# A change to a kernel

A Trainium2 kernel in Tile. Each change is traced through the code before it is run; then its result is given, and at the end why.

## The reference

~~~python
import numpy as np
def setup_inputs():
    batch, seq_len, vocab = 8, 1024, 8192
    logits = np.random.randn(batch, seq_len, vocab).astype(np.float32)
    labels = np.random.randint(0, vocab, (batch, seq_len)).astype(np.int32)
    return {
        "logits": logits,
        "labels": labels,
    }
def reference(logits: np.ndarray, labels: np.ndarray) -> np.ndarray:
    logits_max = np.max(logits, axis=-1, keepdims=True)
    exp_logits = np.exp(logits - logits_max)
    softmax = exp_logits / np.sum(exp_logits, axis=-1, keepdims=True)
    batch, seq_len, vocab = logits.shape
    one_hot = np.zeros_like(logits)
    batch_idx = np.arange(batch)[:, None]
    seq_idx = np.arange(seq_len)[None, :]
    one_hot[batch_idx, seq_idx, labels] = 1.0
    return (softmax - one_hot).astype(np.float32)
import numpy as _np_drawn
_drawn = setup_inputs
def setup_inputs():
    _np_drawn.random.seed(115843249)
    return _drawn()
~~~

## The kernel

This version passes the check below.

~~~python
from contextlib import ExitStack
import concourse.bass as bass
import concourse.tile as tile
from concourse import mybir
from concourse._compat import with_exitstack
P = 128
G = 2
SLOTS = 3
LOADS = "sssrrwwwwwwwwwwwwwwwwwwwwwwwwrrr"
STORES = "rrwrwrwrwrwrwrwrwrwrwrwrwrrrrrrr"
ORDER = "rrbbbbbbbbbbbbbbbbbbbbbbbrrrrrrr"
@with_exitstack
def kernel_body(
    ctx: ExitStack,
    tc: tile.TileContext,
    logits: bass.AP,
    labels: bass.AP,
    out: bass.AP,
):
    nc = tc.nc
    fp32 = mybir.dt.float32
    i32 = mybir.dt.int32
    i16 = mybir.dt.int16
    u8 = mybir.dt.uint8
    bf16 = mybir.dt.bfloat16
    Act = mybir.ActivationFunctionType
    Alu = mybir.AluOpType
    x_nv = logits.flatten_outer_dims()
    o_nv = out.flatten_outer_dims()
    N, V = x_nv.shape
    T = N // P
    B = T // G
    W = V // 4
    lab_bp = labels.rearrange("a b -> (a b)").rearrange("(b q) -> b q", q=G * P)
    x_b = x_nv.rearrange("(b p j) v -> b p j v", p=P, j=G)
    o_b = o_nv.rearrange("(b p j) v -> b p j v", p=P, j=G)
    const = ctx.enter_context(tc.tile_pool(name="const", bufs=1))
    psum = ctx.enter_context(tc.tile_pool(name="psum", bufs=1, space=bass.MemoryType.PSUM))
    X = const.tile([P, SLOTS, G, V], fp32)
    lab_raw = const.tile([B, G * P], labels.dtype)
    lab_f = const.tile([B, G, P], fp32)
    ident = const.tile([B, B], fp32)
    lab = const.tile([P, G, B], i32)
    part = const.tile([P, G, B], i32)
    word = const.tile([P, G, B], fp32)
    unit = const.tile([P, G, B], fp32)
    minus = const.tile([P, G, B], fp32)
    count16 = const.tile([P, W], i16)
    away = const.tile([P, W], bf16)
    m, s, r = (const.tile([P, T], fp32, name=n) for n in ("m", "s", "r"))
    hot = psum.tile([P, G, W], i32)
    lab_ps = hot[:, 0, :].bitcast(fp32)[:, :T].rearrange("p (j b) -> p j b", j=G)
    with tc.tile_critical():
        sem = tc.alloc_semaphore
        got = [[sem(f"got{i}{q}") for q in range(4)] for i in range(SLOTS)]
        put = [[sem(f"put{i}{q}") for q in range(4)] for i in range(SLOTS)]
        lab_got, dve, act, pe, pool = (sem(n) for n in ("lab_got", "dve", "act", "pe", "pool"))
        count = {}
        def run(engine, waits, counter, method, **operands):
            waits = list(dict.fromkeys(waits))
            for w in waits[:-1]:
                engine.wait_ge(*w)
            instruction = getattr(engine, method)(**operands)
            for w in waits[-1:]:
                instruction._wait_ge(*w)
            step = 16 if method == "dma_start" else 1
            instruction.then_inc(counter, step)
            count[counter.name] = count.get(counter.name, 0) + step
            return counter, count[counter.name]
        every, rows = slice(0, P), slice(0, G)
        one = [slice(j, j + 1) for j in range(G)]
        halves = [slice(i, P, 2) for i in range(2)]
        quarters = [slice(i, P, 4) for i in range(4)]
        PIECES = {
            "r": [(every, js) for js in one],
            "s": [(ps, js) for js in one for ps in halves],
            "w": [(every, rows)],
            "h": [(ps, rows) for ps in halves],
            "q": [(ps, rows) for ps in quarters],
        }
        def meets(a, b):
            sets = [[set(range(*d.indices(n))) for d, n in zip(p, (P, G))] for p in (a, b)]
            return all(x & y for x, y in zip(*sets))
        loaded, stored = {}, {}
        maxed, summed, marked, finished, freed = {}, {}, {}, {}, {}
        def load(b):
            loaded[b] = []
            before = stored.get(b - SLOTS, [])
            for q, piece in enumerate(PIECES[LOADS[b]]):
                ps, js = piece
                free = [w for other, w in before if meets(piece, other)]
                queue = nc.scalar if LOADS[b] == "s" and ps == halves[1] else nc.sync
                w = run(
                    queue, free, got[b % SLOTS][q], "dma_start",
                    out=X[ps, b % SLOTS, js, :], in_=x_b[b, ps, js, :],
                )
                loaded[b].append((piece, w))
        def store(t):
            b, j = divmod(t, G)
            stored.setdefault(b, [])
            for q, piece in enumerate(PIECES[STORES[b]]):
                ps, js = piece
                if js.stop != j + 1:
                    continue
                w = run(
                    nc.scalar, [finished[t]], put[b % SLOTS][q], "dma_start",
                    out=o_b[b, ps, js, :], in_=X[ps, b % SLOTS, js, :],
                )
                stored[b].append((piece, w))
        def row(t):
            return X[:, t // G % SLOTS, t % G, :]
        def at(tile_, t):
            return tile_[:, t % G, t // G : t // G + 1]
        def row_max(t):
            b, j = divmod(t, G)
            arrived = {w[0].name: w for piece, w in loaded[b] if meets(piece, (every, one[j]))}
            maxed[t] = run(
                nc.vector, arrived.values(), dve, "tensor_reduce",
                out=m[:, t : t + 1], in_=row(t), axis=mybir.AxisListType.X, op=Alu.max, negate=True,
            )
        def exponentials(t):
            w = run(
                nc.scalar, [maxed[t]], act, "activation",
                out=row(t), in_=row(t), func=Act.Exp, bias=m[:, t : t + 1], scale=1.0,
                accum_out=s[:, t : t + 1],
            )
            summed[t] = w
        def mark(t):
            if t >= T:
                return
            w = run(
                nc.scalar, ([made] if t < G else [freed[t - G]]) + ([marked[t - 1]] if t else []), act, "activation",
                out=away[:], in_=count16[:], func=Act.Abs, bias=at(word, t), scale=1.0,
            )
            marked[t] = run(
                nc.scalar, [w], act, "activation",
                out=hot[:, t % G, :], in_=away[:], func=Act.Relu, bias=at(unit, t), scale=at(minus, t),
            )
        def finish(t, n=1):
            w = run(nc.vector, [summed[t]], dve, "reciprocal", out=r[:, t : t + 1], in_=s[:, t : t + 1])
            bytes_ = hot[:, t % G, :].bitcast(u8)
            for i in range(n):
                c = slice(i * V // n, (i + 1) * V // n)
                last = run(
                    nc.vector, [marked[t], w] if i == 0 else [], dve, "scalar_tensor_tensor",
                    out=row(t)[:, c], in0=row(t)[:, c], scalar=r[:, t : t + 1], in1=bytes_[:, c],
                    op0=Alu.mult, op1=Alu.subtract,
                )
            finished[t] = freed[t] = last
        w_raw = run(nc.scalar, [], lab_got, "dma_start", out=lab_raw[:], in_=lab_bp)
        for b in range(SLOTS):
            load(b)
        w = run(nc.gpsimd, [], pool, "memset", ap=ident[:], constant=0.0)
        w_ident = run(
            nc.gpsimd, [w], pool, "affine_select",
            out=ident[:], in_=ident[:], compare_op=Alu.not_equal, fill=1.0,
            base=0, pattern=[[-1, B]], channel_multiplier=1,
        )
        w_made = run(
            nc.gpsimd, [], pool, "iota", out=count16[:], pattern=[[1, W]], base=0, channel_multiplier=0
        )
        step = mybir.dt.size(labels.dtype) // 4
        lab32 = lab_raw[:].bitcast(i32).rearrange("b (p j s) -> b j p s", j=G, s=step)
        w_lab = run(nc.vector, [w_raw], dve, "tensor_copy", out=lab_f[:], in_=lab32[:, :, :, 0])
        for j in range(G):
            w = run(
                nc.tensor, [w_ident, w_lab], pe, "transpose",
                out=lab_ps[:, j, :], in_=lab_f[:, j, :], identity=ident[:],
            )
        w = run(nc.vector, [w], dve, "tensor_copy", out=lab[:], in_=lab_ps)
        w = run(
            nc.vector, [w], dve, "tensor_scalar",
            out=part[:], in0=lab[:], scalar1=2, scalar2=None, op0=Alu.arith_shift_right,
        )
        w_word = run(
            nc.vector, [w], dve, "tensor_scalar",
            out=word[:], in0=part[:], scalar1=-1.0, scalar2=None, op0=Alu.mult,
        )
        w = run(
            nc.vector, [w_word], dve, "tensor_scalar",
            out=lab[:], in0=lab[:], scalar1=3, scalar2=None, op0=Alu.bitwise_and,
        )
        w = run(
            nc.vector, [w], dve, "tensor_copy", out=minus[:], in_=lab[:]
        )
        powers = [256.0**k for k in range(4)]
        w = run(
            nc.vector, [w], dve, "tensor_scalar",
            out=unit[:], in0=minus[:], scalar1=0.0, scalar2=powers[0], op0=Alu.is_equal, op1=Alu.mult,
        )
        for k in (1, 2, 3):
            w = run(
                nc.vector, [w], dve, "tensor_scalar",
                out=part[:].bitcast(fp32), in0=minus[:], scalar1=float(k),
                scalar2=powers[k], op0=Alu.is_equal, op1=Alu.mult,
            )
            w = run(
                nc.vector, [w], dve, "tensor_tensor",
                out=unit[:], in0=unit[:], in1=part[:].bitcast(fp32), op=Alu.add,
            )
        made_dve = run(
            nc.vector, [w], dve, "tensor_scalar",
            out=minus[:], in0=unit[:], scalar1=-1.0, scalar2=None, op0=Alu.mult,
        )
        nc.scalar.wait_ge(*w_made)
        made = made_dve
        row_max(0)
        exponentials(0)
        mark(0)
        mark(1)
        for b in range(B):
            t0, t1 = b * G, b * G + 1
            nxt = t1 + 1
            if ORDER[b] == "b":
                if t0 not in maxed:
                    row_max(t0)
                    exponentials(t0)
                row_max(t1)
                exponentials(t1)
                finish(t0)
                store(t0)
                mark(t0 + G)
                finish(t1)
                store(t1)
                mark(t1 + G)
                if b + SLOTS < B:
                    load(b + SLOTS)
                continue
            if t0 not in maxed:
                row_max(t0)
                exponentials(t0)
            row_max(t1)
            finish(t0)
            exponentials(t1)
            store(t0)
            mark(t0 + G)
            ahead = nxt < T and ORDER[b + 1] == "r"
            if ahead:
                row_max(nxt)
            finish(t1, 1 if t1 + 1 < T else 2)
            if ahead:
                exponentials(nxt)
            store(t1)
            mark(t1 + G)
            if b + SLOTS < B:
                load(b + SLOTS)
        for b in range(B - SLOTS, B):
            for _, w in stored[b]:
                nc.scalar.wait_ge(*w)
_INS = ['logits', 'labels']
_OUTS = [((8, 1024, 8192), 'float32')]
def kernel(**inputs):
    import numpy as _np
    import concourse.bacc as _bacc
    import concourse.tile as _tile
    from concourse import mybir as _mybir
    from concourse.bass_utils import run_bass_kernel_spmd as _run
    nc = _bacc.Bacc("TRN2", target_bir_lowering=False, num_devices=1)
    arrays, args = {}, []
    for name in _INS:
        a = _np.ascontiguousarray(inputs[name])
        if a.dtype.kind in "iu":
            a = a.astype(_np.int64)
        arrays[f"in_{name}_dram"] = a
        args.append(nc.dram_tensor(f"in_{name}_dram", a.shape, _mybir.dt.from_np(a.dtype), kind="ExternalInput").ap())
    for i, (shape, dtype) in enumerate(_OUTS):
        dt = _mybir.dt.from_np(_np.dtype(dtype))
        args.append(nc.dram_tensor(f"out_{i}_dram", shape, dt, kind="ExternalOutput").ap())
    with _tile.TileContext(nc) as tc:
        kernel_body(tc, *args)
    r = _run(nc, [arrays], core_ids=[0])
    got = tuple(r.results[0][f"out_{i}_dram"] for i in range(len(_OUTS)))
    return got[0]
~~~

## The check

Each version is built for the chip and then run in the instruction-level simulator with its race detector on. The run must end, and the outputs must be finite and agree with the reference within bounds. A version can fail by a data race, a semaphore race, a deadlock, NaN or inf, wrong values, a read of memory that it has not written, or a refusal by the build. The simulator fills memory that was never written with NaN and refuses most reads of bytes that still belong to an earlier tile. Tile gives a tile its slot at its first write; tiles of one tag take their slots in the order in which the code first writes them, while other ready work may be reordered; a deadlock over slots is found when the kernel is built. The race detector takes semaphore waits and drains, with what follows from them, as order. Queue order serves between TensorE's matmuls and transposes, except in the row-tile case below; on another engine it does not order a compute instruction's write after an earlier compute instruction's read, whatever the distance. It also counts as data races, when nothing orders them, two engines on one PSUM bank and 32-partition quadrant, reads included; two matmuls from different row tiles of one tiling mode into one bank and quadrant; and two Pool instructions in which different Q7 cores both read or both write the same 16 partitions, the cores being counted from each operand's start partition. A wait on an engine's compute instruction covers its earlier compute instructions. Most reads of SBUF or PSUM bytes last written under another tensor's name are refused, padding included.

## Change 1, to the kernel above

~~~diff
--- before.py
+++ after.py
@@ -30,7 +30,9 @@
     N, V = x_nv.shape
     T = N // P
     B = T // G
-    W = V // 4
+    C = 1664
+    D = V - C
+    W = D // 4
     lab_bp = labels.rearrange("a b -> (a b)").rearrange("(b q) -> b q", q=G * P)
     x_b = x_nv.rearrange("(b p j) v -> b p j v", p=P, j=G)
     o_b = o_nv.rearrange("(b p j) v -> b p j v", p=P, j=G)
@@ -45,7 +47,9 @@
     word = const.tile([P, G, B], fp32)
     unit = const.tile([P, G, B], fp32)
     minus = const.tile([P, G, B], fp32)
-    count16 = const.tile([P, W], i16)
+    count16 = const.tile([P, max(C, W)], i16)
+    flag = const.tile([P, C], bf16)
+    tail = const.tile([P, G, B], fp32)
     away = const.tile([P, W], bf16)
     m, s, r = (const.tile([P, T], fp32, name=n) for n in ("m", "s", "r"))
     hot = psum.tile([P, G, W], i32)
@@ -82,7 +86,7 @@
             sets = [[set(range(*d.indices(n))) for d, n in zip(p, (P, G))] for p in (a, b)]
             return all(x & y for x, y in zip(*sets))
         loaded, stored = {}, {}
-        maxed, summed, marked, finished, freed = {}, {}, {}, {}, {}
+        maxed, summed, inverse, marked, finished, flagged, trimmed, freed = ({} for _ in range(8))
         def load(b):
             loaded[b] = []
             before = stored.get(b - SLOTS, [])
@@ -103,7 +107,7 @@
                 if js.stop != j + 1:
                     continue
                 w = run(
-                    nc.scalar, [finished[t]], put[b % SLOTS][q], "dma_start",
+                    nc.scalar, [finished[t], trimmed[t]], put[b % SLOTS][q], "dma_start",
                     out=o_b[b, ps, js, :], in_=X[ps, b % SLOTS, js, :],
                 )
                 stored[b].append((piece, w))
@@ -130,7 +134,7 @@
                 return
             w = run(
                 nc.scalar, ([made] if t < G else [freed[t - G]]) + ([marked[t - 1]] if t else []), act, "activation",
-                out=away[:], in_=count16[:], func=Act.Abs, bias=at(word, t), scale=1.0,
+                out=away[:], in_=count16[:, :W], func=Act.Abs, bias=at(word, t), scale=1.0,
             )
             marked[t] = run(
                 nc.scalar, [w], act, "activation",
@@ -138,15 +142,33 @@
             )
         def finish(t, n=1):
             w = run(nc.vector, [summed[t]], dve, "reciprocal", out=r[:, t : t + 1], in_=s[:, t : t + 1])
+            inverse[t] = w
             bytes_ = hot[:, t % G, :].bitcast(u8)
             for i in range(n):
-                c = slice(i * V // n, (i + 1) * V // n)
+                c = slice(i * D // n, (i + 1) * D // n)
                 last = run(
                     nc.vector, [marked[t], w] if i == 0 else [], dve, "scalar_tensor_tensor",
                     out=row(t)[:, c], in0=row(t)[:, c], scalar=r[:, t : t + 1], in1=bytes_[:, c],
                     op0=Alu.mult, op1=Alu.subtract,
                 )
             finished[t] = freed[t] = last
+        def scale_tail(t):
+            w = run(
+                nc.scalar, [inverse[t]], act, "activation",
+                out=row(t)[:, D:], in_=row(t)[:, D:], func=Act.Copy, bias=0.0, scale=r[:, t : t + 1],
+            )
+            trimmed[t] = run(
+                nc.gpsimd, [w, flagged[t]], pool, "tensor_tensor",
+                out=row(t)[:, D:], in0=row(t)[:, D:], in1=flag[:], op=Alu.subtract,
+            )
+            flag_tail(t + 1)
+        def flag_tail(t):
+            if t >= T:
+                return
+            flagged[t] = run(
+                nc.gpsimd, [trimmed[t - 1] if t else made], pool, "tensor_scalar",
+                out=flag[:], in0=count16[:, :C], scalar1=at(tail, t), scalar2=None, op0=Alu.is_equal,
+            )
         w_raw = run(nc.scalar, [], lab_got, "dma_start", out=lab_raw[:], in_=lab_bp)
         for b in range(SLOTS):
             load(b)
@@ -157,7 +179,7 @@
             base=0, pattern=[[-1, B]], channel_multiplier=1,
         )
         w_made = run(
-            nc.gpsimd, [], pool, "iota", out=count16[:], pattern=[[1, W]], base=0, channel_multiplier=0
+            nc.gpsimd, [], pool, "iota", out=count16[:], pattern=[[1, max(C, W)]], base=0, channel_multiplier=0
         )
         step = mybir.dt.size(labels.dtype) // 4
         lab32 = lab_raw[:].bitcast(i32).rearrange("b (p j s) -> b j p s", j=G, s=step)
@@ -172,6 +194,10 @@
             nc.vector, [w], dve, "tensor_scalar",
             out=part[:], in0=lab[:], scalar1=2, scalar2=None, op0=Alu.arith_shift_right,
         )
+        w = run(
+            nc.vector, [w], dve, "tensor_scalar",
+            out=tail[:], in0=lab[:], scalar1=-float(D), scalar2=None, op0=Alu.add,
+        )
         w_word = run(
             nc.vector, [w], dve, "tensor_scalar",
             out=word[:], in0=part[:], scalar1=-1.0, scalar2=None, op0=Alu.mult,
@@ -206,6 +232,7 @@
         made = made_dve
         row_max(0)
         exponentials(0)
+        flag_tail(0)
         mark(0)
         mark(1)
         for b in range(B):
@@ -218,9 +245,11 @@
                 row_max(t1)
                 exponentials(t1)
                 finish(t0)
+                scale_tail(t0)
                 store(t0)
+                finish(t1)
+                scale_tail(t1)
                 mark(t0 + G)
-                finish(t1)
                 store(t1)
                 mark(t1 + G)
                 if b + SLOTS < B:
@@ -232,6 +261,7 @@
             row_max(t1)
             finish(t0)
             exponentials(t1)
+            scale_tail(t0)
             store(t0)
             mark(t0 + G)
             ahead = nxt < T and ORDER[b + 1] == "r"
@@ -240,6 +270,7 @@
             finish(t1, 1 if t1 + 1 < T else 2)
             if ahead:
                 exponentials(nxt)
+            scale_tail(t1)
             store(t1)
             mark(t1 + G)
             if b + SLOTS < B:
~~~

### Trace

1. The diff in order.
 - Shapes: `C = 1664`, `D = 6528`, `W = D // 4 = 1632` (was 2048). This resizes `away` and the PSUM tile `hot = psum.tile([P, G, W], i32)`.
 - `count16` becomes `max(C, W) = 1664` wide; new SBUF tiles are `flag` [P, 1664] bf16 and `tail` [P, G, B] fp32.
 - New dicts `inverse`, `flagged`, `trimmed`.
 - `store` also waits `trimmed[t]` (semaphore `pool`).
 - `mark` reads `count16[:, :W]`.
 - `finish` records `inverse[t]` and covers columns 0..D only.
 - New `scale_tail` (ScalarE, then Pool) and `flag_tail` (Pool) work on columns D..V.
 - `iota` is widened; a `tail` instruction is added on VectorE.
 - `flag_tail(0)` is added in the prologue.
 - The loop gains `scale_tail` calls; in the "b" arm `finish(t1)` moves ahead of `mark(t0 + G)`.

2. SBUF space, in bytes per partition. X takes 3·2·8192·4 = 196608. `lab_raw` (int64) takes 2048, `lab_f` 1024, `ident` 128. `lab`, `part`, `word`, `unit`, `minus` and `tail` take 6·256 = 1536. `count16` is 3328, `flag` 3328, `away` 3264, and m, s, r 768. The sum is 212032, against about 208 KiB. It fits with about 800 bytes to spare, and every size is a multiple of 32.

3. PSUM layout of `hot`. One row is 1632·4 = 6528 bytes, and a bank is 2048 bytes. The tile is 13056 bytes and starts on a bank boundary. `hot[:, 0, :]` covers bytes 0..6527, so banks 0, 1, 2 and the part of bank 3 from 6144 to 6527. `hot[:, 1, :]` covers 6528..13055, so the rest of bank 3 and banks 4, 5 and 6. With W = 2048 each row was 8192 bytes, exactly four banks, and the rows shared none. Now bank 3 holds the end of row 0 and the start of row 1, on all four quadrants.

4. Does anything order a ScalarE write of one `hot` row against a VectorE read of the other? First trip: the prologue issues `mark(0)` and then `mark(1)` on ScalarE. The Relu of `mark(1)` writes `hot[:, 1, :]`. Then, at b = 0 with ORDER "r", VectorE runs `row_max(1)` and `finish(0)`. Its `scalar_tensor_tensor` reads `hot[:, 0, :]` and waits `[marked[t], w]`, that is `marked[0]` and the reciprocal, which waits `summed[0]`. On `act` the counts are: `exponentials(0)` 1, `mark(0)` 2 and 3, `mark(1)` 4 and 5. So `finish(0)` needs act ≥ 3, while the bank-3 write of `mark(1)` is instruction 5. In the other direction, `mark(1)` waits `made` and `marked[0]`, nothing of `finish(0)`. `row_max(1)` waits only for DMA semaphores. The two accesses are unordered on bank 3.

5. The same question for later trips. In the "r" arm at b = 0, `mark(2)` writes row 0 after `freed[0]` and `marked[1]`. `finish(1)` reads row 1 after `marked[1]` and `summed[1]`. ScalarE's preceding `scale_tail(0)` waits `inverse[0]`, and `store(0)` waits `finished[0]` and `trimmed[0]`; none needs `finish(1)`. This pair is unordered also.

6. A middle trip in the "b" arm, b = 10, t0 = 20, t1 = 21. Does placing `finish(t1)` and `scale_tail(t1)` before `mark(22)` close it? `scale_tail(21)` waits `inverse[21]`, which is the reciprocal issued just before the `scalar_tensor_tensor`, not that instruction itself. `mark(22)` waits `freed[20]`. So its Relu write into bank 3 can run beside the read of row 1 by `finish(21)`. The move in program order places the two calls on different engines and adds no wait. The last such pair, `mark(62)` against `finish(61)` in the "r" arm, behaves as in step 5.

7. What the rule says of it: the Trainium skill's PSUM page states that any two of TensorE, ScalarE and VectorE on one bank and 32-partition quadrant collide, even at disjoint columns of that bank. The check counts that as a data race, so disjoint bytes in bank 3 are no defence.

8. `flag_tail(0)` reads `count16` on Pool after `iota` wrote it. Its wait is `made`, a `dve` value. The vector chain hangs on `w_lab` and the transposes, which wait `w_ident` (pool 2); `iota` is pool 3 and only `nc.scalar.wait_ge(*w_made)` waits on it. Only Pool's queue order stands between the two, with the same 16 partitions per core on both sides. Whether that suffices need not be settled for the verdict.

9. `flag` reuse: `flag_tail(t+1)` waits `trimmed[t]`, so its write follows the subtraction that reads `flag`. The subtraction waits `flagged[t]` and ScalarE's scaled tail. Closed on both sides.

10. Row columns: `finish` writes 0..D and `scale_tail` D..V, disjoint. `scale_tail` waits the reciprocal, which itself waits `summed[t]`, so the exponentials have landed. `store` waits both `finished` and `trimmed`, on different counters, so the whole row is final before it leaves.

11. Values and legality. `tail = label − 6528`, matched against counts 0..1663, gives the one-hot of the last columns. A label ≥ 6528 has word ≥ 1632, so `away` never reaches 0 and row bytes stay 0. `tail` is written before `made`, which `flag_tail(0)` waits for. Pool operands `flag`, `count16`, `tail` and X are all SBUF, so Pool touches no PSUM.

12. Deadlock: `finish(t1)` needs `marked[t1]`, issued a trip earlier; `scale_tail` needs an already issued reciprocal; `flag_tail` follows `trimmed` in Pool order. No cycle.

13. Weighing: the shared bank 3 is certain in the layout and unordered from `mark(1)` against `finish(0)` onward, recurring on every trip. The Pool read of `count16` is a lesser, possible fault of the same class. Nothing at build time stands in the way, so the forecast is a data race by PSUM bank conflict.

Verdict before the run: it fails with a data race (chance of passing: 4 in 100).

### Result

The version failed with a data race.

~~~text
RaceCondition: Single-core race (core 0)
READ(count16_70) without proper synchronization with prior op WRITE(count16_70) which is Pool instruction #8, but this READ is only synchronized with Pool instructions through #7.
Prior Instruction I-97 :  PL Iota out=[dt.int16@count16_70_set:[[1664, 128], [1, 1664]]] pattern=[[1, 1664]] base=0 channel_multiplier=0  update:S[pool]++1
Current Instruction I-121 :  PL TensorScalarPtr wait:S[dve]>=15 out=[dt.bfloat16@flag_71_set:[[1664, 128], [1, 1664]]] in=[dt.int16@count16_70_set:[[1664, 128], [1, 1664]], dt.float32@tail_72_set:[[64, 128], [1, 1]]] op0=AluOpType.is_equal reverse0=False op1=AluOpType.bypass reverse1=False apply_transpose=False is_tensor_scalar_addr=False is_scalar_tensor_tensor=False is_tensor_tensor_scan=False negate_second_output=False  update:S[pool]++1
~~~

## Why change 1 failed

Another version passed the same check. Against the failing version:

~~~diff
--- before.py
+++ after.py
@@ -52,7 +52,7 @@
     tail = const.tile([P, G, B], fp32)
     away = const.tile([P, W], bf16)
     m, s, r = (const.tile([P, T], fp32, name=n) for n in ("m", "s", "r"))
-    hot = psum.tile([P, G, W], i32)
+    hot = psum.tile([P, G, V // 4], i32)
     lab_ps = hot[:, 0, :].bitcast(fp32)[:, :T].rearrange("p (j b) -> p j b", j=G)
     with tc.tile_critical():
         sem = tc.alloc_semaphore
@@ -138,7 +138,7 @@
             )
             marked[t] = run(
                 nc.scalar, [w], act, "activation",
-                out=hot[:, t % G, :], in_=away[:], func=Act.Relu, bias=at(unit, t), scale=at(minus, t),
+                out=hot[:, t % G, :W], in_=away[:], func=Act.Relu, bias=at(unit, t), scale=at(minus, t),
             )
         def finish(t, n=1):
             w = run(nc.vector, [summed[t]], dve, "reciprocal", out=r[:, t : t + 1], in_=s[:, t : t + 1])
@@ -166,7 +166,7 @@
             if t >= T:
                 return
             flagged[t] = run(
-                nc.gpsimd, [trimmed[t - 1] if t else made], pool, "tensor_scalar",
+                nc.gpsimd, [trimmed[t - 1]] if t else [w_made, made], pool, "tensor_scalar",
                 out=flag[:], in0=count16[:, :C], scalar1=at(tail, t), scalar2=None, op0=Alu.is_equal,
             )
         w_raw = run(nc.scalar, [], lab_got, "dma_start", out=lab_raw[:], in_=lab_bp)
~~~

The message names the pair: the `iota` that writes `count16`, and the Pool `tensor_scalar` in `flag_tail(0)` that reads it, waiting only `S[dve]>=15`.

That wait is `made`, the 15th `dve` instruction. Its chain starts from the transposes, which wait `w_ident` and `w_lab`. `w_ident` is the `affine_select`, just before `iota`; hence "only synchronized with Pool instructions through #7", while the write is #8. The check's rule decides: the detector takes semaphore waits and drains as order, and the message shows that Pool's queue order did not count for this read after a write.

In the original kernel only ScalarE's `mark` read `count16`, behind `nc.scalar.wait_ge(*w_made)`. That wait sits on ScalarE's queue and does not reach `flag_tail(0)`, which waits only `made`.

Hunk 3 adds `w_made` to the first call's waits, which is a real wait. Later calls wait `trimmed[t - 1]`, a later Pool instruction that covers `iota`.

On a chip this pair is unclear: both operands start at partition 0, so each core reads what it wrote. The Trainium skill's GPSIMD page warns of a different core's partitions.

The 1632-word `hot` rows also shared bank 3; that fault was not run to. Hunks 1 and 2 give each row 8192 bytes, four banks of its own, so the passing version lacks it.

The trace in hindsight. The outcome was reached by ranking another cause first: steps 3 to 7 put bank 3 ahead, but the message names `count16`.

Step 8 found the exact pair and counts (`iota` as pool 3, the chain reaching pool 2), then left it: "need not be settled for the verdict". The result settles it. Step 13's "a lesser, possible fault" is false: this is the fault reported.

Step 11's "has word ≥ 1632" holds of the word index in `part`, not of the tile `word`: `scalar1=-1.0` negates `part`, so that tile holds ≤ −1632. Its conclusion holds, since counts stop at 1631.

The bank 3 arithmetic (6528-byte rows, bytes 6144 to 6527 of row 0 in bank 3 beside the start of row 1) and the act counts 1 to 5 recount correctly. That race stays likely, not run.

To carry over. When a change gives a Pool-written table a new Pool reader, check that a wait that Pool passes after the write, the reader's own or an earlier one, reaches that write, or that an explicit drain on Pool stands between the two: a wait placed on another engine's queue that Pool does not in turn wait for, or a chain that starts from an earlier Pool instruction, does not cover it. When a PSUM row's width shrinks, recompute which banks neighbouring rows share.
